# A change to a kernel

A Trainium2 kernel in raw Bass. Each change is traced through the code before it is run; then its result is given, and at the end why.

## The inputs

From the reference program:

~~~python
D_MODEL = 1024
BATCH = 1
SEQ = 2048
DEPTH = 1
DEC_BATCH = 8
DEC_SEQ = 1
PAST_LEN = 4096
PAGE_SIZE = 128
D_MIX = D_MODEL
D_ATT = D_MIX // 2
D_POOL = D_MIX - D_ATT
N_HEADS = 8
V_DIM = D_ATT // N_HEADS
NOPE_DIM = 64
ROPE_DIM = 32
QK_DIM = NOPE_DIM + ROPE_DIM
Q_LORA = 256
KV_LORA = 128
ROPE_BASE = 10000.0
POOL_WINDOWS = (2, 4, 8, 16)
N_POOL_GROUPS = len(POOL_WINDOWS)
POOL_GROUP = D_POOL // N_POOL_GROUPS
POOL_PREV = max(POOL_WINDOWS) - 1
Q_BLOCK = 128
EPS = 1e-6
SM_SCALE = QK_DIM ** -0.5
OFF_Q = 0
OFF_KV = OFF_Q + Q_LORA
OFF_KR = OFF_KV + KV_LORA
OFF_GA = OFF_KR + ROPE_DIM
OFF_U = OFF_GA + D_ATT
OFF_GP = OFF_U + D_POOL
D_IN = OFF_GP + D_POOL
kernel_name = "hymba_mla_pool_decode_step"
_drawn_inputs = setup_inputs
def setup_inputs(seed: int = 0) -> dict:
    key = jax.random.key(seed)
    ks = jax.random.split(key, 32)
    n_pages = PAST_LEN // PAGE_SIZE
    n_pool_pages = (DEC_BATCH * n_pages * 5) // 4
    f32 = jnp.float32
    nrm = lambda k, shp, s=1.0: jax.random.normal(k, shp, f32) * s
    perm = jax.random.permutation(ks[7], n_pool_pages)[: DEC_BATCH * n_pages]
    return {
        "x_prompt": nrm(ks[0], (BATCH, SEQ, D_MODEL)),
        "x_sample": nrm(ks[1], (DEC_BATCH, DEC_SEQ, D_MODEL)),
        "c_prompt": nrm(ks[2], (BATCH, D_MODEL)),
        "c_sample": nrm(ks[3], (DEC_BATCH, D_MODEL)),
        "cache_ckv": nrm(ks[4], (DEPTH, n_pool_pages, PAGE_SIZE, KV_LORA)),
        "cache_krope": nrm(ks[5], (DEPTH, n_pool_pages, PAGE_SIZE, ROPE_DIM)),
        "state_pool": nrm(ks[6], (DEPTH, DEC_BATCH, POOL_PREV, D_POOL)),
        "page_table": perm.reshape(DEC_BATCH, n_pages).astype(jnp.int32),
        "ada_w": nrm(ks[8], (DEPTH, D_MODEL, 3 * D_MODEL), D_MODEL ** -0.5),
        "ada_b": nrm(ks[9], (DEPTH, 3 * D_MODEL), 0.02),
        "norm_w": 1.0 + nrm(ks[10], (DEPTH, D_MODEL), 0.02),
        "w_in": nrm(ks[11], (DEPTH, D_MODEL, D_IN), D_MODEL ** -0.5),
        "q_norm_w": 1.0 + nrm(ks[12], (DEPTH, Q_LORA), 0.02),
        "w_uq": nrm(ks[13], (DEPTH, Q_LORA, N_HEADS, QK_DIM), Q_LORA ** -0.5),
        "kv_norm_w": 1.0 + nrm(ks[14], (DEPTH, KV_LORA), 0.02),
        "w_uk": nrm(ks[15], (DEPTH, KV_LORA, N_HEADS, NOPE_DIM), KV_LORA ** -0.5),
        "w_uv": nrm(ks[16], (DEPTH, KV_LORA, N_HEADS, V_DIM), KV_LORA ** -0.5),
        "w_pool": nrm(ks[17], (DEPTH, N_POOL_GROUPS, POOL_GROUP, POOL_GROUP), POOL_GROUP ** -0.5),
        "b_pool": nrm(ks[18], (DEPTH, N_POOL_GROUPS, POOL_GROUP), 0.01),
        "pool_scale": 1.0 + nrm(ks[19], (DEPTH, D_POOL), 0.05),
        "w_out": nrm(ks[20], (DEPTH, D_MIX, D_MODEL), D_MIX ** -0.5),
        "final_norm_w": 1.0 + nrm(ks[21], (D_MODEL,), 0.02),
    }
def setup_inputs(seed=0):
    import zlib
    import numpy as np
    out = dict(_drawn_inputs(seed))
    spreads = {}
    factors = {'cache_ckv': 7.106,
     'cache_krope': 8.0,
     'norm_w': 3.021,
     'q_norm_w': 8.0,
     'kv_norm_w': 8.075,
     'b_pool': 8.0,
     'pool_scale': 3.213,
     'final_norm_w': 7.661}
    for name, (base, spread) in spreads.items():
        noise = np.random.default_rng([zlib.crc32(name.encode()), seed]).standard_normal(out[name].shape)
        drawn = base * np.exp(spread * noise) if base else spread * noise
        out[name] = __import__('jax').numpy.asarray(drawn.astype(out[name].dtype))
    for name, factor in factors.items():
        out[name] = (out[name] * factor).astype(out[name].dtype)
    return out
~~~

## The kernel

This version passes the check below. Parts that the changes do not touch are left out, as marked.

~~~python
from contextlib import ExitStack
import numpy as np
import concourse.bass as bass
from concourse import mybir
F32 = mybir.dt.float32
F32R = mybir.dt.float32r
BF16 = mybir.dt.bfloat16
I32 = mybir.dt.int32
U32 = mybir.dt.uint32
ALU = mybir.AluOpType
ACT = mybir.ActivationFunctionType
AX = mybir.AxisListType
P = 128
D = 1024
KC = D // P
S = 2048
NB = S // P
DB = 8
# ... lines 19 to 37 left out
TPP = PG // QTR
MASKED = -1e30
BASE = 16896
GRP = 4
# ... lines 42 to 52 left out
def exists(n, count):
    return not isinstance(n, int) or 0 <= n < count
# ... lines 55 to 70 left out
def build(nc, t, o):
# ... lines 72 to 75 left out
    mod_d = nc.dram_tensor("mod_scratch", (NC, 3 * D), F32, kind="Internal").ap()
# ... lines 77 to 98 left out
    with ExitStack() as ctx:
# ... lines 100 to 103 left out
        def sem(name):
            return stage_semaphore(nc, sems, "mod_" + name)
        NX = 3
        xt = m("mod_x", [P, NX, D], F32)
        xs = m("mod_xs", [DB, D], F32)
        wa_raw = m("wa_raw", [P, KC, LA], F32)
        c_sb = m("c_sb", [NC, D], F32)
        c_act = m("c_act", [P, KC, NC], F32)
        vecs = m("vecs", [16, P], F32)
        bias = m("ada_b_rows", [NC, 3 * D], F32)
        mod = m("mod_rows", [NC, 3 * D], F32)
        NA = 5
        ada = m("ada", [P, NA, 3 * D], F32)
# ... lines 117 to 120 left out
        junk_s = m("junk_s", [DB, D], F32)
# ... lines 122 to 158 left out
        def _(act):
# ... lines 160 to 171 left out
            act.activation(wa[0][:], wa_raw[:], ACT.Copy).then_inc(wa_hi_ready, 1)
# ... lines 173 to 195 left out
        def _(dve):
# ... lines 197 to 201 left out
            dve.tensor_scalar(ss_s[:], ss_s[:], 1.0 / D, EPS, ALU.mult, ALU.add).then_inc(var_ready, 1)
# ... lines 203 to 230 left out
            dve.tensor_scalar(ss[:], ss[:], 1.0 / D, EPS, ALU.mult, ALU.add).then_inc(var_ready, 1)
# ... lines 232 to 261 left out
    with ExitStack() as ctx:
# ... lines 263 to 266 left out
        def sem(name):
            return stage_semaphore(nc, sems, "lat_" + name)
        m = Map(nc, wb_at.at)
        xt = m("lat_x", [P, 2, D], F32)
        h32 = m("lat_h32", [P, 2, D], F32)
        hb = [m("lat_h_hi", [P, 2, D], F32R), m("lat_h_lo", [P, 2, D], F32R)]
# ... lines 273 to 317 left out
        def _(act):
            def scale_x(n, b):
                act.wait_ge(x_in[b], 16 * (n // 2 + 1) if isinstance(n, int) else 8 * (n - b) + 16)
                act.activation(xt[:, b, :], xt[:, b, :], ACT.Copy, scale=rstd[:, ds(n, 1)]).then_inc(x_scaled, 1)
            def h_high(n, b):
# ... lines 323 to 325 left out
                act.activation(hb[0][:, b, :], h32[:, b, :], ACT.Copy).then_inc(h_hi, 1)
            def keep_lat(n, b):
                act.wait_ge(lat_turned, n + 1)
                act.activation(lat_t[:, :, ds(n * P, P)], ps_l[:, 0:3 * P].rearrange("p (c s) -> p c s", c=3),
                               ACT.Copy).then_inc(lat_kept, 1)
                act.dma_start(ckv_out[:, ds(n, 1), :], lat[:, b, OFF_KV:OFF_KR].unsqueeze(1)).then_inc(lat_out[b], 16)
                act.dma_start(kr_out[:, ds(n, 1), :], lat[:, b, OFF_KR:LA].unsqueeze(1)).then_inc(lat_out[b], 16)
            def body(i):
# ... lines 334 to 350 left out
                act.activation(wb[0][:, ds(i, 1), :], wraw[:].unsqueeze(1), ACT.Copy).then_inc(wb_hi, 1)
# ... lines 352 to 463 left out
    with ExitStack() as ctx:
# ... lines 465 to 468 left out
        def sem(name):
            return stage_semaphore(nc, sems, "mix_" + name)
# ... lines 471 to 480 left out
        xt = m("mix_x", [P, 2, D], F32)
        h32 = m("mix_h32", [P, D], F32)
# ... lines 483 to 541 left out
        def _(act):
            def scale_x(n, b):
                act.wait_ge(x_in[b], 8 * (n - b) + 16)
                act.activation(xt[:, b, :], xt[:, b, :], ACT.Copy, scale=rstd[:, ds(n, 1)]).then_inc(x_scaled, 1)
            def h_high(s, e, b):
# ... lines 547 to 549 left out
                act.activation(hb[0][:, e, :, b * P:(b + 1) * P], h32[:].rearrange("p (c s) -> p c s", c=KC),
                               ACT.Copy).then_inc(h_hi, 1)
            def keep_u(s, g):
                act.wait_ge(u_done, 4 * s + g + 1)
                act.wait_ge(halo_ready, 4 * s + g + 1)
                act.activation(u_ext[:, g, PREV:], ps_u[:, g % 2, 0:T], ACT.Copy)
# ... lines 556 to 754 left out
    def first_work():
        steps, nv = [], 0
        for n in range(NCH):
            while nv * NCH < n * NB:
                steps.append(("values", nv))
# ... lines 760 to 763 left out
        return steps + [("values", n) for n in range(nv, NB)]
    first = first_work()
    LASTG = NGRP - 1
    with ExitStack() as ctx:
# ... lines 768 to 771 left out
        def sem(name):
            return stage_semaphore(nc, sems, "att_" + name)
# ... lines 774 to 844 left out
        def _(act):
            def prepare(g, slot, c):
                cols = slice(c * 512, (c + 1) * 512)
                act.wait_ge(k_done, NGRP * g + c + 1)
                act.activation(kk[slot][0][0:NOPE, cols], ps_k[0:NOPE, :], ACT.Copy).then_inc(k_hi_ready, 1)
                act.wait_ge(q32_ready, NGRP * g + c + 1)
                act.activation(q[slot][0][0:QK, cols], q32[0:QK, c % 2, :], ACT.Copy).then_inc(q_hi_ready, 1)
            def keep_max(g, slot, I):
                act.wait_ge(m_turned, NGRP * g + I + 1)
                act.activation(q[slot][0][QK:QK + 1, I * 512:(I + 1) * 512], ps_k[0:1, :], ACT.Copy).then_inc(m_kept, 1)
            def weights_high(g):
# ... lines 856 to 858 left out
                act.activation(wq[0][:], wq_raw[:], ACT.Copy)
                act.activation(wk[0][:, 0:NOPE], wk_raw[:], ACT.Copy).then_inc(wq_hi_ready, 1)
# ... lines 861 to 880 left out
            for c in range(NGRP):
                act.activation(lat_hi[:, :, c * 512:(c + 1) * 512], lat_t[:, :, c * 512:(c + 1) * 512],
                               ACT.Copy).then_inc(lat_hi_ready, 1)
                if c == 0:
                    act.wait_ge(wv_in, 16)
                    act.activation(wv[0][:], wv_raw[:], ACT.Copy).then_inc(wv_hi_ready, 1)
            act.wait_ge(filled, 1)
            for c in range(NGRP):
                cols = slice(c * 512, (c + 1) * 512)
                act.wait_ge(kr_turned, c + 1)
                act.activation(kr_cols[NOPE:QK, cols], (ps_s if c < 2 else ps_p)[0:ROPE, c % 2, :], ACT.Copy).then_inc(kr_copied, 1)
                act.wait_ge(kr_copied, c + 1)
                for e in range(2):
                    last = act.activation(kk[e][0][NOPE:QK, cols], kr_cols[NOPE:QK, cols], ACT.Copy)
# ... lines 895 to 897 left out
            for what, n in first:
                if what == "values":
                    act.wait_ge(v_done, n + 1)
                    act.activation(v[:, n, :, 0:VD], ps_o[:, n % 2, :].rearrange("p (h d) -> p h d", h=H),
                                   ACT.Copy).then_inc(v_kept, 1)
# ... lines 903 to 1013 left out
        def _(pe):
# ... lines 1015 to 1069 left out
            def values(h, k):
                I, j = tiles[k]
                c0, _ = tile_cols(k)
                pe.wait_ge(exp_done, NT * h + k + 1)
                if j == 0 and exists(NGRP * h + I - 2, NGRP * H):
                    pe.wait_ge(att_ready, NGRP * h + I - 1)
                for r in range(c0 // P, GRP):
                    last = pe.matmul(ps_o[:, I % 2, r * VW:(r + 1) * VW], pt[:, k % 4, r * P - c0:(r + 1) * P - c0],
                                     v[:, j, ds(h, 1), :].squeeze(1), start=(j == 0 and r == 0), stop=(j == GRP * I + r),
                                     skip_group_check=True)
                last.then_inc(pv_done, 1)
            def body(h, e):
                for k in range(NT):
# ... lines 1083 to 1093 left out
                    if k:
                        values(h, k - 1)
                    elif exists(h - 1, H):
                        values(h - 1, NT - 1)
# ... lines 1098 to 1104 left out
                pe.wait_ge(lat_lo_ready[c % 2], c // 2 + 1)
                prepare(0, 0, c)
            pe.wait_ge(wv_ready, 1)
            pe.wait_ge(kr_hi_ready, NGRP)
            for what, n in first:
                if what == "values":
                    if n >= 2:
                        pe.wait_ge(v_kept, n - 1)
                    cols = slice(n * P, (n + 1) * P)
                    mm3(pe, ps_o[:, n % 2, :], [lat_hi[:, QC, cols], lat_lo[:, QC, cols]], [wv[0][:], wv[1][:]],
                        True, True).then_inc(v_done, 1)
                elif what == "maxima":
                    maxima(0, 0, n)
                else:
                    turn(0, n)
            pe.wait_ge(filled, 2)
            pe.wait_ge(v_kept, NB)
            pe.wait_ge(kr_lo_ready, 1)
            peeled(pe, HP, lambda i: [body(2 * i + e, e) for e in range(2)])
            values(H - 1, NT - 1)
    stay = Map(nc, after_lat)
    wo = [stay("wo_hi", [P, KC, D], F32R), stay("wo_lo", [P, KC, D], F32R)]
    ms = [stay("ms_hi", [P, KC, P], F32R), stay("ms_lo", [P, KC, P], F32R)]
    ck = [stay(f"ck{e}", [P, TPP, KVL], F32) for e in range(2)]
    cr = [stay(f"cr{e}", [P, TPP, ROPE], F32) for e in range(2)]
    wuv_s = stay("s_wuv", [P, DATT], F32)
    crow = stay("s_crow", [1, DB, KVL], F32)
    qabs = stay("s_qabs", [P, DB, H], F32)
    qr = stay("s_qr", [P, DB, GRP, H], F32)
    new_row = stay("s_new_row", [1, DB, H], F32)
    new_col = stay("s_new_col", [H, DB], F32)
    page_x = stay("s_page_x", [P, DB], U32)
    m2 = Map(nc, after_lat - 3 * S * 4)
    z = m2("s_z", [DB, DIN], F32)
    mixed = m2("s_mixed", [DB, D], F32)
    cache_in = [nc.alloc_semaphore("cache_in0"), nc.alloc_semaphore("cache_in1")]
    QT = TPP // GRP
    ckv_q = t["cache_ckv"].rearrange("a n (c s) k -> (a n c) (s k)", c=QTR)
    kr_q = t["cache_krope"].rearrange("a n (c s) k -> (a n c) (s k)", c=QTR)
    NQ = t["cache_ckv"].shape[1] * QTR
    def gather(pool, n, e):
        for tile, rows in ((ck[e], ckv_q), (cr[e], kr_q)):
            pool.indirect_dma_start(tile[:].rearrange("p s k -> p (s k)"), None, rows,
                                    bass.IndirectOffsetOnAxis(ap=page_x[:, n:n + 1], axis=0),
                                    bounds_check=NQ - 1, oob_is_err=True).then_inc(cache_in[e], 16)
    with ExitStack() as ctx:
        sems = []
        ctx.callback(release, nc, sems)
        def psum(name, shape):
            return ctx.enter_context(nc.psum_tensor("smp_" + name, shape, F32))
# ... lines 1155 to 1161 stand in the diff
        lat = ms2("s_lat", [DB, LA], F32)
        rot = ms2("s_rot", [DB, H, ROPE], F32)
        wsum = ms2("s_wsum", [DB, DPOOL], F32)
        assert ms2.at <= after_lat
        wuq_s = m("s_wuq", [P, QC, H * QK], F32)
        wuk_s = m("s_wuk", [P, H * NOPE], F32)
        wp_s = m("s_wpool", [P, NG, P], F32)
        rows = m("s_rows", [DB, 2, DPOOL], F32)
        qn_w = m("s_qn_w", [DB, QL + KVL], F32)
        tab = m("s_tab", [DB, 2, ROPE], F32)
        stat = m("s_stat", [DB, 2], F32)
        lat_c = m("s_lat_c", [P, 3, DB], F32)
        krt = m("s_krt", [ROPE, DB], F32)
        qrow = m("s_q", [DB, H, QK], F32)
        qn_c = m("s_qn_c", [NOPE, H, DB], F32)
        wuk_t = m("s_wuk_t", [NOPE, H, P], F32)
        page_i = m("s_page_i", [DB, NPG], I32)
        page_f = m("s_page_f", [DB, NPG], F32)
        page_c = m("s_page_c", [NPG, DB], F32)
        spread = m("s_spread", [NPG, P], F32)
        quarter = m("s_quarter", [P, 1], F32)
        pool_c = m("s_pool_c", [P, NG, DB], F32)
        ps_t = psum("ps_t", [P, 2, 512])
        ps_r = psum("ps_r", [P, 512])
        ps_s = psum("ps_s", [P, 2, 512])
        ps_m = psum("ps_m", [P, 512])
        ps_o = psum("ps_o", [P, 512])
# ... lines 1189 to 1195 stand in the diff
            sem("lat_ready"), sem("kr_ready"), sem("silu_ready"))
        setup_pe, setup_dve, out_done, zeroed = sem("setup_pe"), sem("setup_dve"), sem("out_done"), sem("zeroed")
        wo_hi_ready = sem("wo_hi_ready")
        wo_lo_ready = [sem("wo_lo_ready0"), sem("wo_lo_ready1")]
        w_out = t["w_out"].rearrange("a (c p) n -> p (a c) n", p=P)
        prev = t["state_pool"].rearrange("a b s c -> (a b) s c")
        u_col = LA + OFF_U
        block = ctx.enter_context(nc.Block())
        @block.sync
        def _(sp):
            sp.dma_start(page_i[:], t["page_table"]).then_inc(page_in, 16)
            sp.dma_start(spread[:], t["c_spread"]).then_inc(page_in, 16)
            sp.dma_start(quarter[:], t["c_quarter"]).then_inc(page_in, 16)
            sp.dma_start(z[:], zs_d).then_inc(z_in, 16)
            sp.dma_start(qn_w[:, 0:QL], t["q_norm_w"].rearrange("a n -> (a n)").partition_broadcast(DB)).then_inc(tab_in, 16)
            sp.dma_start(qn_w[:, QL:], t["kv_norm_w"].rearrange("a n -> (a n)").partition_broadcast(DB)).then_inc(tab_in, 16)
            sp.dma_start(tab[:], t["c_rope_sample"].rearrange("t b r -> b t r")).then_inc(tab_in, 16)
            sp.dma_start(rows[:, 0, :], t["b_pool"].rearrange("a g c -> (a g c)").partition_broadcast(DB)).then_inc(tab_in, 16)
            sp.dma_start(rows[:, 1, :], t["pool_scale"].rearrange("a c -> (a c)").partition_broadcast(DB)).then_inc(tab_in, 16)
            at = 0
            for g in range(NG):
                w = 2 << g
                sp.dma_start(state[:, at:at + w - 1, :], prev[:, PREV + 1 - w:, g * P:(g + 1) * P]).then_inc(state_in, 16)
                at += w - 1
            sp.dma_start(o[7].rearrange("a b s c -> (a b) s c")[:, 0:PREV - 1, :], prev[:, 1:, :]).then_inc(out_done, 16)
            sp.dma_start(o[7].rearrange("a b s c -> (a b) s c")[:, PREV - 1:, :],
                         zs_d[:, u_col:u_col + DPOOL].unsqueeze(1)).then_inc(out_done, 16)
            sp.wait_ge(lat_ready, 1)
            sp.dma_start(o[5].rearrange("a b s k -> (a b s) k"), lat[:, OFF_KV:OFF_KR]).then_inc(out_done, 16)
            sp.dma_start(o[6].rearrange("a b s k -> (a b s) k"), lat[:, OFF_KR:LA]).then_inc(out_done, 16)
            sp.wait_ge(out_done, 64)
            sp.dma_start(crow[:], o[5].rearrange("a b s k -> (a s) b k")).then_inc(crow_in, 16)
            sp.wait_ge(crow_in, 16)
        @block.gpsimd
        def _(pool):
            pool.wait_ge(page_ready, 1)
            gather(pool, 0, 0)
            gather(pool, 1, 1)
            pool.memset(qr[:], 0.0)
            for part in ms:
                last = pool.memset(part[:].bitcast(F32), 0.0)
# ... lines 1237 to 1254 stand in the diff
            act.wait_ge(var_ready, 1)
            act.activation(stat[:], stat[:], ACT.Sqrt).then_inc(sd_ready, 1)
# ... lines 1257 to 1267 stand in the diff
            def kept(ins):
                step[0] += 1
                ins.then_inc(setup_dve, 1)
# ... lines 1271 to 1277 stand in the diff
            dve.wait_ge(page_turned, 1)
            dve.tensor_copy(page_c[:], ps_o[0:NPG, 0:DB]).then_inc(page_step, 1)
            dve.wait_ge(page_turned, 2)
            dve.tensor_scalar(page_x[:], ps_o[:, DB:2 * DB], quarter[:], None, ALU.add).then_inc(page_ready, 1)
            dve.wait_ge(ss_ready, 1)
            dve.tensor_scalar(stat[:, 0:1], stat[:, 0:1], 1.0 / QL, EPS, ALU.mult, ALU.add)
            dve.tensor_scalar(stat[:, 1:2], stat[:, 1:2], 1.0 / KVL, EPS, ALU.mult, ALU.add).then_inc(var_ready, 1)
            dve.wait_ge(tab_in, 80)
            dve.tensor_tensor(lat[:, OFF_KR:LA], z[:, OFF_KR:LA], tab[:, 0, :], ALU.mult)
            dve.tensor_tensor(rot[:, 0, 0:16], z[:, OFF_KR + 16:LA], tab[:, 1, 0:16], ALU.mult)
            dve.tensor_tensor(rot[:, 0, 16:32], z[:, OFF_KR:OFF_KR + 16], tab[:, 1, 16:32], ALU.mult).then_inc(rot_step, 1)
            dve.wait_ge(rot_step, 1)
            dve.tensor_tensor(lat[:, OFF_KR:LA], lat[:, OFF_KR:LA], rot[:, 0, :], ALU.add).then_inc(rot_step, 1)
            dve.wait_ge(sd_ready, 1)
            dve.reciprocal(stat[:], stat[:]).then_inc(kr_ready, 1)
            dve.wait_ge(kr_ready, 1)
            dve.scalar_tensor_tensor(out=lat[:, 0:QL], in0=z[:, 0:QL], scalar=stat[:, 0:1], in1=qn_w[:, 0:QL],
                                     op0=ALU.mult, op1=ALU.mult)
            dve.scalar_tensor_tensor(out=lat[:, OFF_KV:OFF_KR], in0=z[:, OFF_KV:OFF_KR], scalar=stat[:, 1:2], in1=qn_w[:, QL:],
                                     op0=ALU.mult, op1=ALU.mult).then_inc(lat_ready, 1)
            dve.wait_ge(setup_pe, 1)
            dve.tensor_copy(lat_c[:], ps_m[:, 0:3 * DB].rearrange("p (c b) -> p c b", c=3))
            kept(dve.tensor_copy(krt[:], ps_m[0:ROPE, 3 * DB:4 * DB]))
            dve.wait_ge(setup_pe, 2)
            kept(dve.tensor_copy(qrow[:].rearrange("b h d -> b (h d)").rearrange("b (k n) -> b k n", k=2),
                                 ps_s[0:DB, :, 0:H * QK // 2]))
            dve.wait_ge(setup_dve, 2)
            dve.tensor_tensor(rot[:, :, 0:16], qrow[:, :, NOPE + 16:QK],
                              tab[:, 1, 0:16].unsqueeze(1).broadcast_to([DB, H, 16]), ALU.mult)
            kept(dve.tensor_tensor(rot[:, :, 16:32], qrow[:, :, NOPE:NOPE + 16],
                                   tab[:, 1, 16:32].unsqueeze(1).broadcast_to([DB, H, 16]), ALU.mult))
            dve.wait_ge(setup_dve, 3)
            kept(dve.tensor_tensor(qrow[:, :, NOPE:QK], qrow[:, :, NOPE:QK],
                                   tab[:, 0, :].unsqueeze(1).broadcast_to([DB, H, ROPE]), ALU.mult))
            dve.wait_ge(setup_dve, 4)
            kept(dve.tensor_tensor(qrow[:, :, NOPE:QK], qrow[:, :, NOPE:QK], rot[:], ALU.add))
            dve.wait_ge(setup_pe, 3)
            kept(dve.tensor_copy(wuk_t[:].rearrange("p h k -> p (h k)").rearrange("p (a n) -> p a n", a=2), ps_t[0:NOPE]))
            dve.wait_ge(setup_pe, 4)
            dve.tensor_copy(qn_c[:], ps_o[0:NOPE, 0:H * DB].rearrange("p (h b) -> p h b", h=H))
            dve.wait_ge(zeroed, 1)
            for g in range(GRP):
                last = dve.tensor_copy(qr[g * ROPE:(g + 1) * ROPE, :, g, :],
                                       ps_o[0:ROPE, H * DB:2 * H * DB].rearrange("p (h b) -> p b h", h=H))
            kept(last)
            dve.wait_ge(setup_pe, 5)
            kept(dve.tensor_copy(qabs[:], ps_m[:, 0:H * DB].rearrange("p (h b) -> p b h", h=H)))
            dve.wait_ge(setup_pe, 6)
            dve.tensor_copy(new_row[:], ps_a[0:1, 0:DB * H].rearrange("p (b h) -> p b h", b=DB))
# ... lines 1327 to 1403 left out
    assert QT == 8 and NI % 2 == 0 and NB == 2 * DB
    item_of = {n: j for j, (what, n) in enumerate(ITEMS) if what == "t"}
    def scored_before(j):
        what, n = ITEMS[j]
        if what == "r":
            return QT // 2 * n
        return max([g + 1 for g, i in item_of.items() if i < j and i % 2 == j % 2] +
                   [g + 1 - QT for g, i in item_of.items() if i > j and i % 2 == j % 2])
    UNITS = 4 * KC
    HU = UNITS // 2
    with ExitStack() as ctx:
# ... lines 1415 to 1418 left out
        def sem(name):
            return stage_semaphore(nc, sems, "out_" + name)
        mo2 = Map(nc, m2.at)
        gs = mo2("out_gate_s", [DB, D], F32)
# ... lines 1423 to 1435 left out
        gate = m("gate", [P, D], F32)
        fn_w = m("fn_w", [P, D], F32)
# ... lines 1438 to 1440 left out
        xr = [m(f"x_rows{b}", [P, D], F32) for b in range(2)]
        mh = [m(f"mixed_hi{b}", [P, KC, P], F32R) for b in range(2)]
        ml = [m(f"mixed_lo{b}", [P, KC, P], F32R) for b in range(2)]
        y = [m(f"y{b}", [P, D], F32) for b in range(2)]
        junk = m("out_junk", [P, 2, D], BF16)
# ... lines 1446 to 1470 left out
        def _(sp):
            def load(n, b):
                sp.dma_start(ar[b][:].unsqueeze(1), att_blocks[:, ds(n, 1), :]).then_inc(r_in[b], 16)
                sp.dma_start(ga[b][:].unsqueeze(1), gate_att_blocks[:, ds(n, 1), :]).then_inc(r_in[b], 16)
                sp.dma_start(pc[b][:], pool_cols[:, :, ds(n * P, P)]).then_inc(r_in[b], 16)
            def load_x(n, b):
                sp.dma_start(xr[b][:].unsqueeze(1), x_blocks[:, ds(n, 1), :]).then_inc(x_in[b], 16)
            def body(i):
                for b in range(2):
                    n = 2 * i + b
                    if exists(n + 2, NB):
                        sp.wait_ge(lo_pool, n + 1)
                        sp.wait_ge(turned, n + 1)
                        load(n + 2, b)
                        sp.wait_ge(y_sum, 3 * n + 3)
                        load_x(n + 2, b)
            for b in range(2):
                load(b, b)
            sp.dma_start(gate[:], mod_d[DB, 2 * D:].partition_broadcast(P)).then_inc(tab_in, 16)
# ... lines 1490 to 1492 left out
            sp.dma_start(gs[:], mod_d[0:DB, 2 * D:]).then_inc(gs_in, 16)
# ... lines 1494 to 1501 left out
        def _(act):
            def high(n, b):
# ... lines 1504 to 1506 left out
                act.activation(mh[b][:, 0:GRP, :], ps_t[:].rearrange("p (c s) -> p c s", c=GRP), ACT.Copy)
                act.activation(mh[b][:, GRP:, :], pc[b][:], ACT.Copy).then_inc(hi_ready, 1)
            def squares(n, b, rows):
                act.wait_ge(y_sum, 3 * n + 3)
                act.activation(junk[0:rows, b, :], y[b][0:rows, :], ACT.Square, accum_out=stat[0:rows, b:b + 1]).then_inc(ss_ready, 1)
            def root(n, b, rows):
                act.wait_ge(var_ready, n + 1)
                act.activation(stat[0:rows, b:b + 1], stat[0:rows, b:b + 1], ACT.Sqrt).then_inc(sd_ready, 1)
            def store(n, b):
                act.wait_ge(y_ready, n + 1)
                act.dma_start(y_blocks[:, ds(n, 1), :], y[b][:].unsqueeze(1)).then_inc(y_out[b], 16)
            def keep(s, j):
                act.wait_ge(piece_turned, NI * s + j + 1)
                if scored_before(j) > 0 or exists(s - 1, DB):
                    act.wait_ge(scored, QT * s + scored_before(j))
                act.activation(crt[:] if ITEMS[j][0] == "r" else ckt[:, 0, :], ps_c[:, 0, :], ACT.Copy).then_inc(piece_kept[0], 1)
            def body(i, e):
                for u in range(UNITS):
                    b, v = divmod(u, HU)
                    n = 2 * i + b
                    if v == 2 and exists(n - 1, NB):
                        squares(n - 1, 1 - b, P)
                    if v == 3 and exists(n - 1, NB):
                        root(n - 1, 1 - b, P)
                    if v == 6 and exists(n - 1, NB):
                        store(n - 1, 1 - b)
                    if v == 8 and exists(n + 1, NB):
                        high(n + 1, 1 - b)
                    if u % 4 == 1 and u // 2 < NI:
                        keep(i, u // 2)
                    if u == 27:
                        act.wait_ge(shifted, i + 1)
                        act.activation(crow_s[:, e, :], crow[:, ds(i, 1), :].squeeze(1), ACT.Copy)
                        act.activation(pr[e][:, 0:TPP, :], pr[e][:, 0:TPP, :], ACT.Exp, scale=SCALE)
                        act.activation(pr[e][0:1, TPP, :], pr[e][0:1, TPP, :], ACT.Exp, scale=SCALE).then_inc(exp_ready, 1)
            high(0, 0)
            peeled(act, DB // 2, lambda i: [body(2 * i + e, e) for e in range(2)])
            squares(NB - 1, 1, P)
            root(NB - 1, 1, P)
            store(NB - 1, 1)
            squares(NB, 0, DB)
            root(NB, 0, DB)
        @block.gpsimd
        def _(pool):
            def gated_rows(n, b):
                pool.wait_ge(r_in[b], 24 * (n - b) + 48)
                pool.tensor_tensor(ar[b][:], ar[b][:], ga[b][:], ALU.mult).then_inc(gated, 1)
            def low(n, b):
                pool.wait_ge(hi_ready, n + 1)
                pool.tensor_tensor(ml[b][:, GRP:, :], pc[b][:], mh[b][:, GRP:, :].bitcast(F32), ALU.subtract).then_inc(lo_pool, 1)
            for b in range(2):
                gated_rows(b, b)
# ... lines 1559 to 1565 stand in the diff
                if n + 1 < NB:
                    low(n + 1, (n + 1) % 2)
                if n + 2 < NB:
                    gated_rows(n + 2, n % 2)
        @block.vector
        def _(dve):
            def low(n, b):
                dve.wait_ge(hi_ready, n + 1)
                dve.tensor_tensor(ml[b][:, 0:GRP, :], ps_t[:].rearrange("p (c s) -> p c s", c=GRP),
                                  mh[b][:, 0:GRP, :].bitcast(F32), ALU.subtract).then_inc(lo_att, 1)
            def gate_half(n, b, k, rows, g_rows):
                dve.wait_ge(half_done, 2 * n + k + 1)
                if k == 0 and exists(n - 2, NB):
                    dve.wait_ge(y_out[b], 8 * (n - b))
                cols = slice(k * 512, (k + 1) * 512)
                dve.tensor_tensor(y[b][0:rows, cols], ps_y[0:rows, k, :], g_rows[:, cols], ALU.mult).then_inc(y_sum, 1)
            def add_x(n, b, rows):
                dve.wait_ge(x_in[b], 8 * (n - b) + 16)
                dve.wait_ge(y_sum, 3 * n + 2)
                dve.tensor_tensor(y[b][0:rows, :], y[b][0:rows, :], xr[b][0:rows, :], ALU.add).then_inc(y_sum, 1)
            def variance(n, b, rows):
                dve.wait_ge(ss_ready, n + 1)
                dve.tensor_scalar(stat[0:rows, b:b + 1], stat[0:rows, b:b + 1], 1.0 / D, EPS, ALU.mult, ALU.add).then_inc(var_ready, 1)
            def normalise(n, b, rows):
                dve.wait_ge(sd_ready, n + 1)
                dve.reciprocal(stat[0:rows, b:b + 1], stat[0:rows, b:b + 1]).then_inc(r_ready, 1)
                dve.wait_ge(r_ready, n + 1)
                dve.scalar_tensor_tensor(out=y[b][0:rows, :], in0=y[b][0:rows, :], scalar=stat[0:rows, b:b + 1], in1=fn_w[0:rows, :],
                                         op0=ALU.mult, op1=ALU.mult).then_inc(y_ready, 1)
            def keep(s, j):
                dve.wait_ge(piece_turned, NI * s + j + 1)
                if scored_before(j) > 0 or exists(s - 1, DB):
                    dve.wait_ge(scored, QT * s + scored_before(j))
                dve.tensor_copy(crt[:] if ITEMS[j][0] == "r" else ckt[:, 1, :], ps_c[:, 1, :]).then_inc(piece_kept[1], 1)
            def tile_maxima(s, e):
                dve.wait_ge(scored, QT * s + QT)
                dve.tensor_reduce(mx8[:, e, :], ps_s[:, 0:TPP * H].rearrange("p (t h) -> p h t", h=H),
                                  AX.X, ALU.max).then_inc(mx_ready, 1)
            def head_maxima(s, e):
                dve.wait_ge(mx_turned, s + 1)
                dve.tensor_reduce(negm[:, e:e + 1], ps_m[0:H, 0:P], AX.X, ALU.max).then_inc(negm_ready, 1)
                dve.wait_ge(negm_ready, 2 * s + 1)
                dve.tensor_tensor(negm[:, e:e + 1], negm[:, e:e + 1], new_col[:, ds(s, 1)], ALU.max).then_inc(negm_ready, 1)
                dve.wait_ge(negm_ready, 2 * s + 2)
                dve.tensor_scalar(diag[:, e, :], ident[0:H, 0:H], negm[:, e:e + 1], -1.0, ALU.mult, ALU.mult).then_inc(diag_ready, 1)
            def shift(s, e):
                dve.wait_ge(negb_done, s + 1)
                dve.tensor_copy(negb[:, e, :], ps_m[:, P:P + H]).then_inc(negb_ready, 1)
                dve.wait_ge(negb_ready, s + 1)
                if exists(s - 2, DB):
                    dve.wait_ge(pv_done, s - 1)
                dve.tensor_tensor(pr[e][:, 0:TPP, :], ps_s[:, 0:TPP * H].rearrange("p (t h) -> p t h", h=H),
                                  negb[:, e, :].unsqueeze(1).broadcast_to([P, TPP, H]), ALU.add)
                dve.tensor_tensor(pr[e][0:1, TPP:TPP + 1, :], new_row[:, ds(s, 1), :], negb[0:1, e, :].unsqueeze(1),
                                  ALU.add).then_inc(shifted, 1)
            def denominators(s, e):
                dve.wait_ge(exp_ready, s + 1)
                dve.tensor_reduce(dsum[:, e, :], pr[e][:, 0:TPP, :].rearrange("p t h -> p h t"), AX.X, ALU.add).then_inc(dsum_ready, 1)
            def divide(s, e):
                dve.wait_ge(pv_done, s + 1)
                dve.reciprocal(rec[:, e, :], ps_o[:, H:2 * H]).then_inc(rec_ready, 1)
                dve.wait_ge(rec_ready, s + 1)
                dve.tensor_tensor(olat[:, :, ds(s, 1)], ps_o[:, 0:H].unsqueeze(2), rec[:, e, :].unsqueeze(2),
                                  ALU.mult).then_inc(olat_ready, 1)
            def body(i, e):
                for u in range(UNITS):
                    b, v = divmod(u, HU)
                    n = 2 * i + b
                    if v == 1 and exists(n - 1, NB):
                        gate_half(n - 1, 1 - b, 1, P, gate)
                        add_x(n - 1, 1 - b, P)
                    if v == 3 and exists(n - 1, NB):
                        variance(n - 1, 1 - b, P)
                    if v == 4 and exists(n - 1, NB):
                        normalise(n - 1, 1 - b, P)
                    if v == 9 and exists(n + 1, NB):
                        low(n + 1, 1 - b)
                    if v == 10:
# ... lines 1644 to 1650 stand in the diff
                    if u == 24:
                        head_maxima(i, e)
                    if u == 26:
                        shift(i, e)
                    if u == 28:
                        denominators(i, e)
            low(0, 0)
            dve.wait_ge(tab_in, 32)
            dve.wait_ge(gs_in, 16)
            peeled(dve, DB // 2, lambda i: [body(2 * i + e, e) for e in range(2)])
            gate_half(NB - 1, 1, 1, P, gate)
            divide(DB - 1, 1)
            dve.wait_ge(fin_pe, 1)
            dve.tensor_tensor(mixed[:, 0:DATT], ps_c[0:DB, 0, :], z[:, LA:LA + DATT], ALU.mult).then_inc(fin_dve, 1)
            dve.wait_ge(fin_pe, 2)
            split = ps_m[:, 0:KC * DB].rearrange("p (c b) -> p c b", c=KC)
            dve.tensor_copy(ms[0][:, :, 0:DB], split).then_inc(fin_dve, 1)
            dve.wait_ge(fin_dve, 2)
            dve.tensor_tensor(ms[1][:, :, 0:DB], split, ms[0][:, :, 0:DB].bitcast(F32), ALU.subtract).then_inc(fin_dve, 1)
            add_x(NB - 1, 1, P)
            variance(NB - 1, 1, P)
            normalise(NB - 1, 1, P)
            for k in range(2):
                gate_half(NB, 0, k, DB, gs)
            add_x(NB, 0, DB)
            variance(NB, 0, DB)
            normalise(NB, 0, DB)
        @block.tensor
        def _(pe):
            def turn(n, b):
                pe.wait_ge(gated, n + 1)
                if exists(n - 1, NB):
                    pe.wait_ge(lo_att, n)
                for c in range(GRP):
                    last = pe.transpose(ps_t[:, c * P:(c + 1) * P], ar[b][:, c * P:(c + 1) * P], ident[:])
                last.then_inc(turned, 1)
            def unit(n, part, v):
                k, c = divmod(v, KC)
                if c == 0 and exists(n - 1, NB + 1):
                    pe.wait_ge(y_sum, 3 * n - 2 + k)
                cols = slice(k * 512, (k + 1) * 512)
                last = mm3(pe, ps_y[:, k, :], [part[0][:, c, :], part[1][:, c, :]],
                           [wo[0][:, c, cols], wo[1][:, c, cols]], c == 0, c == KC - 1)
                if c == KC - 1:
                    last.then_inc(half_done, 1)
            def turn_piece(s, e, j):
                what, g = ITEMS[j]
                if j == 0:
                    pe.wait_ge(cache_in[e], 16 * (s - e) + 32)
                if j >= 2 or exists(s - 1, DB):
                    pe.wait_ge(piece_kept[j % 2], NI // 2 * s + j // 2)
                for k in range(GRP):
                    rows = (ck[e][:, g * GRP + k, :] if what == "t" else
                            cr[e][:, (g * QT // 2 + k) * GRP:(g * QT // 2 + k + 1) * GRP, :].rearrange("p g r -> p (g r)"))
                    last = pe.transpose(ps_c[:, j % 2, k * P:(k + 1) * P], rows, ident[:])
                last.then_inc(piece_turned, 1)
            def score(s, g):
                j = item_of[g]
                k = g % (QT // 2)
                if g == 0 and exists(s - 1, DB):
                    pe.wait_ge(shifted, s)
                if k == 0:
                    r = ITEMS.index(("r", g // (QT // 2)))
                    pe.wait_ge(piece_kept[r % 2], NI // 2 * s + r // 2 + 1)
                pe.wait_ge(piece_kept[j % 2], NI // 2 * s + j // 2 + 1)
                at = g * GRP * H
                pe.matmul(ps_s[:, at:at + GRP * H], crt[:, k * P:(k + 1) * P], qr[:, ds(s, 1), :, :].squeeze(1),
                          start=True, stop=False, skip_group_check=True)
                for x in range(GRP):
                    last = pe.matmul(ps_s[:, at + x * H:at + (x + 1) * H], ckt[:, j % 2, x * P:(x + 1) * P],
                                     qabs[:, ds(s, 1), :].squeeze(1), start=False, stop=(x == GRP - 1), skip_group_check=True)
                last.then_inc(scored, 1)
            def values(s, e, g):
                if g == 0:
                    pe.wait_ge(dsum_ready, s + 1)
                    if exists(s - 1, DB):
                        pe.wait_ge(olat_ready, s)
                for k in range(g * GRP, (g + 1) * GRP):
                    pe.matmul(ps_o[:, 0:H], ck[e][:, k, :], pr[e][:, k, :], start=(k == 0), stop=False)
            def new_value(s, e):
                pe.matmul(ps_o[:, 0:H], crow_s[:, e, :], pr[e][0:1, TPP, :], start=False, stop=True)
                pe.matmul(ps_o[:, H:2 * H], ones[:], dsum[:, e, :], start=True, stop=False)
                pe.matmul(ps_o[:, H:2 * H], ones[0:1, :], pr[e][0:1, TPP, :], start=False, stop=True).then_inc(pv_done, 1)
            def body(i, e):
                for u in range(UNITS):
                    b, v = divmod(u, HU)
                    n = 2 * i + b
                    if v == 0:
                        pe.wait_ge(lo_att, n + 1)
                        pe.wait_ge(lo_pool, n + 1)
                    unit(n, [mh[b], ml[b]], v)
# ... lines 1742 to 1750 stand in the diff
                        if j < NI:
                            turn_piece(i, e, j)
                        if 0 < j <= NI and ITEMS[j - 1][0] == "t":
                            score(i, ITEMS[j - 1][1])
                    if u == 23:
                        if exists(i - 1, DB):
                            pe.wait_ge(negb_ready, i)
                        pe.wait_ge(mx_ready, i + 1)
                        pe.transpose(ps_m[0:H, 0:P], mx8[:, e, :], ident[:]).then_inc(mx_turned, 1)
                    if u == 25:
                        pe.wait_ge(diag_ready, i + 1)
                        pe.matmul(ps_m[:, P:P + H], ones[0:H, :], diag[:, e, :], start=True, stop=True).then_inc(negb_done, 1)
            turn(0, 0)
            peeled(pe, DB // 2, lambda i: [body(2 * i + e, e) for e in range(2)])
            for g in range(QT):
                values(DB - 1, 1, g)
            new_value(DB - 1, 1)
            pe.wait_ge(olat_ready, DB)
            for h in range(H):
                last = pe.matmul(ps_c[0:DB, 0, h * VD:(h + 1) * VD], olat[:, h, :], wuv_s[:, h * VD:(h + 1) * VD], start=True, stop=True)
            last.then_inc(fin_pe, 1)
            pe.wait_ge(fin_dve, 1)
            for c in range(KC):
                last = pe.transpose(ps_m[:, c * DB:(c + 1) * DB], mixed[:, c * P:(c + 1) * P], ident[0:DB, 0:DB])
            last.then_inc(fin_pe, 1)
            pe.wait_ge(fin_dve, 3)
            for v in range(2 * KC):
                unit(NB, ms, v)
_INS = ["x_prompt", "x_sample", "c_prompt", "c_sample", "cache_ckv", "cache_krope", "state_pool", "page_table",
        "ada_w", "ada_b", "norm_w", "w_in", "q_norm_w", "w_uq", "kv_norm_w", "w_uk", "w_uv",
        "w_pool", "b_pool", "pool_scale", "w_out", "final_norm_w"]
_OUTS = [(1, S, D), (DB, 1, D), (1, 1, S, KVL), (1, 1, S, ROPE), (1, 1, PREV, DPOOL),
         (1, DB, 1, KVL), (1, DB, 1, ROPE), (1, DB, PREV, DPOOL)]
def _constants():
    f32 = np.float32
    inv = (f32(10000.0) ** (-np.arange(0, ROPE, 2, dtype=f32) / f32(ROPE))).astype(f32)
    def tables(pos):
        ang = (pos.astype(f32)[:, None] * inv[None, :]).astype(f32).astype(np.float64)
        cos, sin = np.cos(ang).astype(f32), np.sin(ang).astype(f32)
        return np.concatenate([cos, cos], 1), np.concatenate([-sin, sin], 1)
    cos, sin = tables(np.arange(S))
    cos_s, sin_s = tables(np.full(DB, NPG * PG))
    tok = np.arange(P)
    late = np.where(tok[None, :] <= tok[:, None], 0.0, MASKED)
    windows = 2 ** (np.arange(NG) + 1)
    return {
        "c_ident": np.eye(P, dtype=f32),
        "c_mask_q": late.astype(f32),
        "c_mask_k": np.ascontiguousarray(late.T).astype(f32),
# ... lines 1800 to 1823 left out
~~~

## The check

Each version is built for the chip and then run in the instruction-level simulator with its race detector on. The run must end, and the outputs must be finite and agree with the reference within bounds. A version can fail by a data race, a semaphore race, a deadlock, NaN or inf, wrong values, a read of memory that it has not written, or a refusal by the build. The simulator fills memory that was never written with NaN and refuses most reads of bytes that still belong to an earlier tile. The race detector takes semaphore waits and drains, with what follows from them, as order. Queue order serves between TensorE's matmuls and transposes, except in the row-tile case below; on another engine it does not order a compute instruction's write after an earlier compute instruction's read, whatever the distance. It also counts as data races, when nothing orders them, two engines on one PSUM bank and 32-partition quadrant, reads included; two matmuls from different row tiles of one tiling mode into one bank and quadrant; and two Pool instructions in which different Q7 cores both read or both write the same 16 partitions, the cores being counted from each operand's start partition. A wait on an engine's compute instruction covers its earlier compute instructions. Most reads of SBUF or PSUM bytes last written under another tensor's name are refused, padding included.

## Change 1, to the kernel above

~~~diff
--- before.py
+++ after.py
@@ -1155,7 +1155,8 @@
         def sem(name):
             return stage_semaphore(nc, sems, "smp_" + name)
         m = Map(nc, stay.at)
-        wo_raw = m("wo_raw", [P, 2, D], F32)
+        NW = 4
+        wo_raw = m("wo_raw", [P, NW, D], F32)
         state = m("state", [DB, sum((2 << g) - 1 for g in range(NG)), P], F32)
         ms2 = Map(nc, m2.at)
         junk = ms2("s_junk", [DB, OFF_KR], F32)
@@ -1189,7 +1190,7 @@
         ps_a = psum("ps_a", [P, 512])
         z_in, tab_in, w_in2, state_in, page_in, crow_in = (
             sem("z_in"), sem("tab_in"), sem("w_in"), sem("state_in"), sem("page_in"), sem("crow_in"))
-        wo_in = [sem("wo_in0"), sem("wo_in1")]
+        wo_in = [sem(f"wo_in{k}") for k in range(NW)]
         page_turned = sem("page_turned")
         page_step, page_ready, ss_ready, var_ready, sd_ready, rot_step, lat_ready, kr_ready, silu_ready = (
             sem("page_step"), sem("page_ready"), sem("ss_ready"), sem("var_ready"), sem("sd_ready"), sem("rot_step"),
@@ -1237,18 +1238,18 @@
             last.then_inc(zeroed, 1)
             for n in range(0, KC, 2):
                 pool.wait_ge(wo_hi_ready, n + 1)
-                pool.tensor_tensor(wo[1][:, n, :], wo_raw[:, n % 2, :], wo[0][:, n, :].bitcast(F32),
+                pool.tensor_tensor(wo[1][:, n, :], wo_raw[:, n % NW, :], wo[0][:, n, :].bitcast(F32),
                                    ALU.subtract).then_inc(wo_lo_ready[0], 1)
         @block.scalar
         def _(act):
             def load(n):
-                act.dma_start(wo_raw[:, n % 2, :], w_out[:, n, :]).then_inc(wo_in[n % 2], 16)
+                act.dma_start(wo_raw[:, n % NW, :], w_out[:, n, :]).then_inc(wo_in[n % NW], 16)
             act.dma_start(wuq_s[:], t["w_uq"].rearrange("a (c p) h d -> p (a c) (h d)", p=P)).then_inc(w_in2, 16)
             act.dma_start(wuk_s[:], t["w_uk"].rearrange("a k h d -> (a k) (h d)")).then_inc(w_in2, 16)
             act.dma_start(wuv_s[:], t["w_uv"].rearrange("a k h d -> (a k) (h d)")).then_inc(w_in2, 16)
             act.dma_start(wp_s[:], t["w_pool"].rearrange("a g c d -> c (a g) d")).then_inc(w_in2, 16)
-            load(0)
-            load(1)
+            for n in range(NW):
+                load(n)
             act.wait_ge(z_in, 16)
             act.activation(junk[:, 0:QL], z[:, 0:QL], ACT.Square, accum_out=stat[:, 0:1])
             act.activation(junk[:, OFF_KV:OFF_KR], z[:, OFF_KV:OFF_KR], ACT.Square, accum_out=stat[:, 1:2]).then_inc(ss_ready, 1)
@@ -1257,11 +1258,11 @@
             act.activation(z[:, LA:LA + DATT], z[:, LA:LA + DATT], ACT.Silu)
             act.activation(z[:, LA + OFF_GP:DIN], z[:, LA + OFF_GP:DIN], ACT.Silu).then_inc(silu_ready, 1)
             for n in range(KC):
-                act.wait_ge(wo_in[n % 2], 16 * (n // 2 + 1))
-                act.activation(wo[0][:, n, :], wo_raw[:, n % 2, :], ACT.Copy).then_inc(wo_hi_ready, 1)
-                if 1 <= n < KC - 1:
-                    act.wait_ge(wo_lo_ready[(n - 1) % 2], (n - 1) // 2 + 1)
-                    load(n + 1)
+                act.wait_ge(wo_in[n % NW], 16 * (n // NW + 1))
+                act.activation(wo[0][:, n, :], wo_raw[:, n % NW, :], ACT.Copy).then_inc(wo_hi_ready, 1)
+                if n >= 2 and n - 2 + NW < KC:
+                    act.wait_ge(wo_lo_ready[n % 2], n // 2)
+                    load(n - 2 + NW)
         @block.vector
         def _(dve):
             step = [0]
@@ -1271,7 +1272,7 @@
                 return step[0]
             def split(n):
                 dve.wait_ge(wo_hi_ready, n + 1)
-                dve.tensor_tensor(wo[1][:, n, :], wo_raw[:, n % 2, :], wo[0][:, n, :].bitcast(F32),
+                dve.tensor_tensor(wo[1][:, n, :], wo_raw[:, n % NW, :], wo[0][:, n, :].bitcast(F32),
                                   ALU.subtract).then_inc(wo_lo_ready[1], 1)
             dve.wait_ge(page_in, 48)
             dve.tensor_copy(page_f[:], page_i[:]).then_inc(page_step, 1)
@@ -1559,7 +1560,7 @@
             low(0, 0)
             for n in range(NB):
                 s = n // 2
-                if n % 2 == 0 and 1 <= s < DB - 1:
+                if n % 2 == 1 and 1 <= s < DB - 1:
                     pool.wait_ge(cache_in[(s + 1) % 2], 16 * (s - 1 - (s - 1) % 2) + 32)
                     pool.wait_ge(pv_done, s)
                     gather(pool, s + 1, (s + 1) % 2)
@@ -1644,7 +1645,7 @@
                         gate_half(n, b, 0, P, gate)
                     if u % 4 == 3 and u // 2 < NI:
                         keep(i, u // 2)
-                    if u == 10 and exists(i - 1, DB):
+                    if u == 2 * QT + 2 and exists(i - 1, DB):
                         divide(i - 1, 1 - e)
                     if u == 22:
                         tile_maxima(i, e)
@@ -1742,9 +1743,9 @@
                     if v == 6 and exists(n + 1, NB):
                         turn(n + 1, 1 - b)
                     if exists(i - 1, DB):
-                        if u < QT:
-                            values(i - 1, 1 - e, u)
-                        if u == QT:
+                        if u % 2 == 0 and u // 2 < QT:
+                            values(i - 1, 1 - e, u // 2)
+                        if u == 2 * QT:
                             new_value(i - 1, 1 - e)
                     if u % 2 == 1:
                         j = u // 2
~~~

### Trace

1. The hunks, in order.
- H1: `wo_raw` grows from [P, 2, D] to [P, 4, D] fp32, 8 KiB more per partition; later tensors of map `m` shift.
- H2: `wo_in` goes from 2 to 4 semaphores.
- H3: Pool low split reads slot `n % NW`.
- H4: ACT `load` uses slot and semaphore `n % NW`; four loads up front.
- H5: ACT copy loop: new wait on `wo_in`, new reload condition and wait on `wo_lo_ready`.
- H6: DVE `split` reads slot `n % NW`.
- H7: out stage, Pool `gather` moves from even to odd `n` (`ck`, `cr`, `cache_in`, `pv_done`).
- H8: DVE `divide(i - 1)` moves from u = 10 to u = 2·8+2 = 18 (`ps_o`, `rec`, `olat`, `olat_ready`).
- H9: PE `values(i - 1)` spread over u = 0, 2, …, 14; `new_value` at u = 16.

2. H1, H2, space. The bound check and the sizes of the earlier stages are in lines left out; the total cannot be formed. `stay` holds wo 64 KiB, ms 8, ck 2×16, cr 2×4 (TPP = QT·GRP = 32), about 116 KiB; `m` holds wo_raw 16, state 26×512 B = 13, wuq 6, the rest about 24. The base `after_lat` is not printed. Two more semaphores are small against the 256 on the core, of which some are reserved. No refusal follows from the printed lines.

3. H4, H5, ACT loop, KC = 8. Loads 0..3 fill slots 0..3, each `wo_in[k]` reaching 16. Reload condition `n >= 2 and n + 2 < 8` holds for n = 2..5.
- n=2: wait `wo_lo_ready[0] >= 1` (Pool's chunk 0), load(4) into slot 0.
- n=3: `wo_lo_ready[1] >= 1` (DVE's chunk 1), load(5) into slot 1.
- n=4: `wo_lo_ready[0] >= 2` (chunk 2), load(6) into slot 2.
- n=5: `wo_lo_ready[1] >= 2` (chunk 3), load(7) into slot 3.
All eight chunks get loaded. Copies 0..3 wait for 16, copies 4..7 for 32, on the slot's own semaphore.

4. Is a slot overwritten while still read? Slot 0's readers are ACT copy 0 and Pool subtract 0. Pool waited on `wo_hi_ready >= 1` before subtracting, so `wo_lo_ready[0] >= 1` implies both reads have finished. The same chain covers slots 1 to 3, given that DVE calls `split` for odd chunks in rising order; the calls are in lines left out, but semaphore index 1 and Pool's `range(0, KC, 2)` fit only that division.

5. Can `wo_in[k] >= 16` be met by the wrong DMA? The Trainium skill, "DMA: Bandwidth & Descriptors", warns that two DMAs in flight on one semaphore can fill each other's count. Load(k+4) is issued after the ACT wait for 16 on slot k and after the subtract of chunk k, so one DMA is in flight per semaphore. Pool and DVE read the slot after `wo_hi_ready`, which follows the `wo_in` wait. Cycle test: ACT now needs chunk n−2's low part at step n, where it earlier needed chunk n−1's; the dependence is weaker, and of `wo_hi_ready` the producers need only `>= n − 1`, already incremented.

6. H9, PE order in body i (UNITS = 32, HU = 16). u=0: `values(i-1, g=0)` waits `dsum_ready >= i` (DVE u=28 of body i−1) and `olat_ready >= i − 1` (divide(i−2), DVE u=18 of body i−1). Both precede. g = 0..7 at u = 0..14 cover k = 0..31, and `new_value` at u=16 closes the group, incrementing `pv_done` to i. Does another `start=True` clear the open group's bits? Between them PE writes `ps_y`, `ps_t`, `ps_c`, `ps_s`, separate PSUM tensors. On `ps_o` the next `start=True` is the second matmul of `new_value`, after columns 0:H are complete. The last sample's values run after the loop, unchanged; `pv_done` ends at 8.

7. `ck[1-e]`, `pr[1-e]`, `crow_s`, `dsum` over the longer window. `turn_piece(i, e, j)` reads `ck[e]`, the other buffer. `shift(s)` rewrites `pr[e]` after `pv_done >= s − 1`, that is after sample s−2's values. `crow_s[:, e]` is written after `shifted >= i + 1`, which follows that wait. `denominators(i)` writes `dsum[:, e]` later on DVE than the same wait. All closed by semaphores, not by position.

8. H8. `divide(i-1)` waits `pv_done >= i`, given at PE u=16. Does PE before u=16 need DVE work at or after u=18? PE u=16 (b=1, v=0, n=2i+1) waits `lo_att >= 2i+2`, from DVE `low(2i+1)` at u=9; `unit` waits `y_sum >= 3n − 2`, the first gate of block 2i at DVE u=10. Piece waits at u ≤ 15 need keeps at earlier u. None lies past 18. DVE u=17 `gate_half(2i, k=1)` needs `half_done`, from PE u=15. Bank question on `ps_o`: DVE reads it in `divide` after `pv_done`; PE's next write is `values(i, g=0)` in body i+1 after `olat_ready >= i`, the second read's increment, which covers the reciprocal too.

9. H7, Pool order. At n = 2s+1, s = 1..6, Pool waits `pv_done >= s`, gathers s+1, then runs `low(2s+2)` and `gated_rows(2s+3)`. `pv_done >= s` comes at PE body s, u=16. What does PE need from Pool up to there? `lo_pool >= 2s+2`, from `low(2s+1)`, issued at Pool n=2s, before the wait. `turn(2s+1)` at u=6 needs `gated >= 2s+2`, from Pool n=2s−1. `low(2s+1)` needs `hi_ready >= 2s+2`, ACT u=8 after that turn. No cycle forms. Had the gather stayed at n=2s, `low(2s+1)` would sit behind the wait; the moved line avoids that.

10. After the wait: `low(2s+2)` feeds PE body s+1 u=0; `gated_rows(2s+3)` feeds u=6 of that body; `turn(2s+2)` at u=22 needs `gated_rows(2s+2)` from Pool n=2s, which needs SP load(2s+2), waiting on `lo_pool`, `turned >= 2s+1` and, before it, `y_sum >= 6s` (DVE body s u=1). All are reached earlier.

11. Gather counts. s=1: buffer 0, wait `cache_in[0] >= 32`, then 64; PE `turn_piece(2, 0, 0)` waits 16·2+32 = 64. s=2: buffer 1, wait 16·(1−1)+32 = 32, then 64; PE for sample 3 waits 16·2+32 = 64. s=6: buffer 1, wait 16·4+32 = 96, then 128; sample 7 waits 16·6+32 = 128. Write after read: gather s+1 overwrites sample s−1's `ck`, `cr`, whose PE transposes and values all precede the matmul incrementing `pv_done` to s. New increments of `cache_in` follow PE's earlier wait by the same chain.

12. Weighing. No race, cycle or missing load was found in the printed lines; the open item is the 8 KiB growth, whose total is unprinted. The riskiest new access is the gather into `ck[(s+1) % 2]` against the delayed `values`, closed by `pool.wait_ge(pv_done, s)`, now placed after `low(2s+1)`. The version is expected to pass.

Verdict before the run: it passes the check (chance of passing: 84 in 100).

### Result

The version passed the check.

## Why change 1 passed

A near version deadlocked:

~~~text
DeadlockException: Deadlock detected!
simulate(): machine quiescent with 8 timeline(s) still parked — deadlock:
  Core 0: PE waits for PL, PL waits for PE.
  The program has branches, so an instruction said to be still to come may never run.
  Core 0: PE is stuck at I-12756 (EventSemaphore, just before kernel.py:68): out_lo_pool (Sem112) is 3 and must be >= 4. PL I-11686 (TensorTensor, kernel.py:1557) would add 1, but comes 4 instructions after I-11680, where PL is stuck; 12 more instructions would add to it.
[cut]
~~~

From that version to this one:

~~~diff
--- before.py
+++ after.py
@@ -1561,5 +1561,5 @@
             for n in range(NB):
                 s = n // 2
-                if n % 2 == 0 and 1 <= s < DB - 1:
+                if n % 2 == 1 and 1 <= s < DB - 1:
                     pool.wait_ge(cache_in[(s + 1) % 2], 16 * (s - 1 - (s - 1) % 2) + 32)
                     pool.wait_ge(pv_done, s)
~~~

The change moves `new_value(i - 1, 1 - e)` on PE from `u == QT` (8) to `u == 2 * QT` (16). Its last matmul is the only printed increment of `pv_done` in the out stage. At u = 16 PE first executes `pe.wait_ge(lo_pool, n + 1)` with n = 2i+1, so `pv_done` reaching s now depends on Pool's `low(2s+1)`. Pool issues that at loop trip n = 2s.

With `if n % 2 == 0`, trip n = 2s waits `pool.wait_ge(pv_done, s)` before `low(n + 1, ...)`, which closes a cycle. For s = 1, Pool has run `low(0)`, `low(1)` and `low(2)`, so `lo_pool` is 3, while PE in body 1 needs 4. The near version's message shows this: "out_lo_pool (Sem112) is 3 and must be >= 4", with the adding TensorTensor I-11686 behind I-11680, which fits the `pv_done` wait: the message says PL waits for PE, and the two DMAs of `gather` and the `hi_ready` wait put the subtract four instructions after it. The original kernel had the even condition too, and was protected because `new_value` at u = 8 came before the u = 16 wait.

`if n % 2 == 1` issues `low(2s+1)` before the wait, while `pool.wait_ge(pv_done, s)` still orders the gather after the reads of `ck` and `cr`. The rule comes from the code: a semaphore wait blocks everything queued behind it. The chip was not run.

The trace in hindsight. Step 9 decided it: it found that PE needs `lo_pool >= 2s+2` before giving `pv_done >= s`, and that the even condition would put `low(2s+1)` behind the wait; the near run confirms this at s = 1 (3 against 4). Two sums in step 2 are off: before any padding the printed `stay` tensors come to about 119.5 KiB, not 116, and the rest of `m` to about 18 KiB, not 24. Neither bears on the result. Step 2 could not form the space total, and step 4 rested on the left-out `split` calls; the pass settles both for the build and the simulator. Step 8 relied on `ITEMS` and `NI`, whose definitions are left out, for the piece waits.

To carry over. When a change moves the instruction that increments a semaphore later in one engine's loop, list the waits that engine now passes first, and check that their producers are queued ahead of the other engine's wait for that same increment.
